# A change to a kernel

A Trainium2 kernel in raw Bass. Each change is traced through the code before it is run; then its result is given, and at the end why.

## The inputs

From the reference program:

~~~python
D_MODEL = 1024
BATCH = 1
SEQ = 512
DEPTH = 2
DEC_BATCH = 1
DEC_SEQ = 32
PAST_LEN = 1024
CHUNK = 64
Q_BLOCK = 128
D_PLE = 256
SB_HEADS = 8
SB_HEAD_DIM = 64
MLA_HEADS = 8
MLA_NOPE = 64
MLA_ROPE = 32
MLA_V = 64
KV_LORA = 128
D_FF = 2816
CONV_W = 3
ROPE_THETA = 10000.0
EPS = 1e-6
SB_W = SB_HEADS * SB_HEAD_DIM
MLA_QW = MLA_HEADS * (MLA_NOPE + MLA_ROPE)
MLA_OW = MLA_HEADS * MLA_V
IN_COLS = 3 * SB_W + MLA_QW + KV_LORA + MLA_ROPE + 2 * D_MODEL
SPLIT_POINTS = (SB_W, 2 * SB_W, 3 * SB_W, 3 * SB_W + MLA_QW, 3 * SB_W + MLA_QW + KV_LORA,
                3 * SB_W + MLA_QW + KV_LORA + MLA_ROPE, 3 * SB_W + MLA_QW + KV_LORA + MLA_ROPE + D_MODEL)
SB_SCALE = SB_HEAD_DIM ** -0.5
MLA_SCALE = (MLA_NOPE + MLA_ROPE) ** -0.5
kernel_name = 'stickbreak_mla_convffn_stream_step'
~~~

The reference program's inputs, by name, type and shape:

~~~text
x_prompt: float32 [1, 512, 1024]
x_sample: float32 [1, 32, 1024]
p_prompt: float32 [2, 1, 512, 256]
p_sample: float32 [2, 1, 32, 256]
cache_sb_k: float32 [2, 1, 1024, 8, 64]
cache_sb_v: float32 [2, 1, 1024, 8, 64]
cache_mla_ckv: float32 [2, 1, 1024, 128]
cache_mla_krope: float32 [2, 1, 1024, 32]
state_ffn_conv: float32 [2, 1, 2, 5632]
w_in: float32 [2, 1024, 4512]
ckv_gain: float32 [2, 128]
w_uk: float32 [2, 128, 8, 64]
w_uv: float32 [2, 128, 8, 64]
w_proj_sb: float32 [2, 512, 1024]
w_proj_mla: float32 [2, 512, 1024]
w_out: float32 [2, 1024, 1024]
g_pre_mix: float32 [2, 1024]
g_post_mix: float32 [2, 1024]
g_pre_ffn: float32 [2, 1024]
g_post_ffn: float32 [2, 1024]
w_up: float32 [2, 1024, 5632]
conv_w: float32 [2, 3, 5632]
conv_b: float32 [2, 5632]
w_down: float32 [2, 2816, 1024]
w_ple_gate: float32 [2, 1024, 1024]
w_ple_proj: float32 [2, 256, 1024]
~~~

## The kernel

This version passes the check below. Parts that the changes do not touch are left out, as marked.

~~~python
from contextlib import ExitStack
import concourse.bass as bass
import numpy as np
from concourse import mybir
F32 = mybir.dt.float32
F32R = mybir.dt.float32r
BF16 = mybir.dt.bfloat16
ALU = mybir.AluOpType
ACT = mybir.ActivationFunctionType
P = 128
DEPTH = 2
D = 1024
KT = D // P
# ... lines 14 to 34 left out
OUT = -1
# ... lines 36 to 80 left out
DOWN_LOWS = ("A11", "S1", "S2", "A12", "S3", "A22")
# ... lines 82 to 101 left out
def build(nc, x_in, p_in, wstream, vec, kc, vc, cct, cc, krc, consts, trig,
          y_out, k_out, v_out, c_out, kr_out, conv_out):
    top = ExitStack()
    with top:
# ... lines 106 to 117 left out
            wsp = sb("wsp", [P, SLOTS, 2, CW], F32R, shared)
        raw = sb("raw", [P, SLOTS, 2, CW])
# ... lines 120 to 182 left out
        DOWN_ON = {"P1": G_B11, "P2": G_B21, "P3": G_B22, "P4": G_T4, "P5": G_T1, "P6": G_T2, "P7": G_T3}
# ... lines 184 to 259 left out
        def ahead(s):
            return AHEAD.get(s, [])
        def after(s):
            return AFTER.get(s, [])
# ... lines 264 to 301 left out
        def block_products(i, j):
            return [("lend", ("P7", i, j)), ("done", ("P1", i, j)), ("lend", ("P5", i, j)), ("done", ("P5", i, j)),
                    ("lend", ("P2", i, j)), ("done", ("P6", i, j)), ("lend", ("P3", i, j)), ("done", ("P2", i, j)),
# ... lines 305 to 375 left out
        ACT_ONLY = {"qr", "rt", "ukt", "sv", "nm", "nmh", "out", "plep", "P1", "P6"}
        DVE_ONLY = {"c", "kr", "v", "ga", "gb", "ya", "yb", "upg", "upv", "P2", "P3", "P4", "P5", "down"}
        def readers(t):
            if t in (("half", 0), ("half", 1)):
                return 0, t[1]
            if t[0] in ("P2", "P4", "P5") and t[1] == OUT:
# ... lines 382 to 397 left out
        def last_tile(c):
# ... lines 399 to 402 left out
            if c in FIRST:
                return "P2", *FIRST[c]
# ... lines 405 to 422 left out
        M_RAW, M_LO = {}, {}
        for j in range(KT):
            for n in ("B", G_T1) if j < NP else ("B", G_T2, G_T3):
                M_RAW[j, n] = M_LO[j, n] = len(M_RAW) + 1
# ... lines 427 to 446 left out
        def down_sums(layer, i, j):
            w, sr = half_k(i) * P, so_raw if i == OUT else s_raw
            p, q = (raw[:, ring_slot(layer, block_chunk(i, m)), 1] for m in BLOCK_PAIRS[i][j])
            return {"S1": sr[:, 0, 1, 0:w], "S2": sr[:, 1, 1, 0:w], "S3": q[:, 0:w], "S4": ukF[:, 1, 0:w],
                    "A11": p[:, 0:w], "A12": p[:, w:2 * w], "A21": q[:, 0:w], "A22": q[:, w:2 * w]}
        def down_parts(layer, i, j, y):
            w, ss = half_k(i) * P, so_s if i == OUT else s_s
            p, q = (wsp[:, ring_slot(layer, block_chunk(i, m)), y] for m in BLOCK_PAIRS[i][j])
            return {"S1": ss[:, 0, y, 0:w], "S2": ss[:, 1, y, 0:w], "S3": q[:, 0:w], "S4": ukT[:, y, 0:w],
                    "A11": p[:, 0:w], "A12": p[:, w:2 * w], "A22": q[:, w:2 * w]}
        DOWN_BY = {"P1": "A11", "P2": "A12", "P3": "S4", "P4": "A22", "P5": "S1", "P6": "S2", "P7": "S3"}
        SUMS = ("S1", "S2", "S3", "S4")
        SUM_STEPS = SUMS + ("S4 low",)
        def sums_made(layer, i, j, n):
            return len(SUM_STEPS) * (layer * len(PAIR_ORDER) + PAIR_ORDER.index((i, j))) + SUM_STEPS.index(n) + 1
        HIGHS = ("A11", "A22") + SUMS
        def highs_made(layer, i, j, n):
            return len(HIGHS) * (layer * len(PAIR_ORDER) + PAIR_ORDER.index((i, j))) + HIGHS.index("A11" if n == "A12" else n) + 1
# ... lines 465 to 477 left out
        names = ("w_hi w_half w_lo p_done act_read dve_read vec_in trig_in act_step dve_step "
# ... lines 479 to 484 left out
                 "mi_raw mi_hi mi_lo conv0 tail_done conv2 gelu_done g_raw g_hi g_lo "
                 "p_hi p_lo").split()
        with ExitStack() as st:
            pre = {n: st.enter_context(nc.semaphore(n)) for n in
                   ("con_in", "late_in", *(f"x_in{k}" for k in range(KT)), "c_in", "y_done0", "y_gate0", "y_raw0", "qr_in", "made", "cast", "x_st", "x_back", "p_in", "conv_st", "squares", "added", "summed", "logs", "roots", "sum_raw", "sum_hi",
# ... lines 490 to 494 left out
            def _(sp_):
# ... lines 496 to 507 left out
                for layer in range(DEPTH):
# ... lines 509 to 554 left out
                    load_to(ST_AT[("out", 5)])
                    sp_.wait_ge(S["mi_raw"], M_RAW[KT - 1, "B"])
                    if layer > 0:
                        sp_.wait_ge(pre["x_st"], 16)
                    x_from = x_dram if layer > 0 else x_in.rearrange("(k p) t -> p k t", p=P)
                    behind = {1: ("out", 3), 2: ("out", 6), 3: ("out", 7), 5: ("pp", 0)}
                    for k in range(KT):
                        if k in behind:
                            load_to(ST_AT[behind[k]])
                        sp_.dma_start(xT[:, k], x_from[:, k]).then_inc(pre["x_back"], 16)
                    load_to(ST_AT[("upg", 0)])
                    sp_.dma_start(mix[:, 0:2, 0:T], p_in[layer].rearrange("(k p) t -> p k t", p=P)).then_inc(pre["p_in"], 16)
                    load_to(ST_AT[("down", LAST, 2)])
                    sp_.wait_ge(S["tail_done"], 2 * FT)
                    sp_.dma_start(conv_out[layer], ctail[:]).then_inc(pre["conv_st"], 16)
                    if layer < DEPTH - 1:
                        load_to(ST_AT[("pleg", 5)])
                        sp_.wait_ge(S["r_mul"], 2 * KT)
                        sp_.wait_ge(S["xn_lo"], 3 * KT)
                        sp_.dma_start(vv[:], vec[layer + 1]).then_inc(SS[layer + 1]["vec_in"], 16)
                        sp_.dma_start(mix[:, 0:2, 0:T], trig.rearrange("p (a t) -> p a t", a=2)).then_inc(SS[layer + 1]["trig_in"], 16)
                    load_to(NST)
                    sp_.wait_ge(pre["conv_st"], 16 * (layer + 1))
                    if layer == DEPTH - 1:
                        for j in range(KT - 1):
                            sp_.wait_ge(S["dve_read"], dread(("pleg", j)))
                            sp_.dma_start(x_dram[:, j], xT[:, j]).then_inc(pre["y_st"], 16)
                        sp_.wait_ge(pre["y_raw0"], 1)
                        sp_.dma_start(x_dram[:, KT - 1, 0:HT], xT[:, KT - 1, 0:HT]).then_inc(pre["y_st"], 16)
                        sp_.wait_ge(S["dve_read"], dread(("pleg", KT - 1)))
                        sp_.dma_start(x_dram[:, KT - 1, HT:T], xT[:, KT - 1, HT:T]).then_inc(pre["y_st"], 16)
                        sp_.wait_ge(pre["y_st"], 16 * (KT + 1))
            @block.gpsimd
            def _(pool):
                for layer in range(DEPTH):
                    S, old = SS[layer], SS[layer - 1]
                    highs = 0
                    PINNED = {("ukuv", 0): ukuv, ("CT", 0): ct_s[0], ("CT", 1): ct_s[1], ("CR", 0): cr_s[0], ("CR", 1): cr_s[1]}
                    for c, ch in enumerate(STREAM):
                        w = chunk_floats(ch)
                        dst = PINNED[ch] if ch in PINNED else wsp[:, ring_slot(layer, ch)]
                        n_raw = layer * NST + c
                        part = raw[:, n_raw % SLOTS, 1, 0:w]
                        if layer == 0 and c == 0:
                            pool.wait_ge(pre["c_in"], 16)
                        else:
                            pool.wait_ge(raw_in[n_raw % SLOTS], 16 * LOADS[n_raw])
                        if layer == 0 and c == 1:
                            pool.wait_ge(S["xn_lo"], KT - 1)
                        if ch == ("CR", 0):
                            pool.wait_ge(S["p_done"], AT[("kv", PAIRS - 1)] + 1)
                        elif ch == ("CR", 1):
                            pool.wait_ge(S["p_done"], AT[("sv", 1)] + 1)
                        elif ch[0] == "CT":
                            pool.wait_ge(S["z_done"], start("m", PAIRS - 1))
                            pool.wait_ge(S["p_done"], AT[("ql", PAIRS - 2)] + 1)
                        elif ch == ("ukuv", 0) and layer > 0:
                            pool.wait_ge(old["dve_read"], dread(("pleg", KT - 1)))
                        if ch in (("upg", 1), ("upv", 1)):
                            pool.wait_ge(S["x_add"], 4 if ch[0] == "upg" else KT)
                        if ch == ("q", 0):
                            if layer == 0:
                                pool.wait_ge(pre["added"], KT - 4)
                            else:
                                pool.wait_ge(S["xn_lo"], KT)
                        if ch == ("pleg", 3):
                            pool.wait_ge(S["x_add"], 2 * KT)
                        if ch in FIRST:
                            continue
# ... lines 624 to 632 stand in the diff
                            pool.wait_ge(pre["cast"], len(CAST) * layer + CAST.index(ch) + 1)
                            if ch not in HALVED:
                                for j in range(4):
                                    f = slice(j * w // 4, (j + 1) * w // 4)
                                    ins = nc.gpsimd.tensor_tensor(dst[:, 1, f], part[:, f], dst[:, 0, f].bitcast(F32), ALU.subtract)
                                ins.then_inc(S["w_lo"], 1)
                                continue
                            for j in range(4):
                                f = slice(j * w // 4, (j + 1) * w // 4)
                                ins = nc.gpsimd.tensor_tensor(dst[:, 1, f], part[:, f], dst[:, 0, f].bitcast(F32), ALU.subtract)
                                if j % 2:
                                    ins.then_inc(S["w_lo" if j == 3 else "w_half"], 1)
                            continue
                        if ch in HALVED:
                            for i in range(2):
                                if layer == 0 and c == 0 and i == 1:
                                    pool.wait_ge(raw_in[0], 16)
                                f = slice(i * w // 2, (i + 1) * w // 2)
                                nc.gpsimd.tensor_copy(dst[:, 0, f], part[:, f]).then_inc(S["w_hi"], 1)
                                highs += 1
                                pool.wait_ge(S["w_hi"], highs)
                                for j in range(2):
                                    f = slice((2 * i + j) * w // 4, (2 * i + j + 1) * w // 4)
                                    ins = nc.gpsimd.tensor_tensor(dst[:, 1, f], part[:, f], dst[:, 0, f].bitcast(F32), ALU.subtract)
                                ins.then_inc(S["w_lo" if i else "w_half"], 1)
                            continue
                        n_hi = 2 if ch in FINE and w == CW else 1
                        for i in range(n_hi):
                            f = slice(i * w // n_hi, (i + 1) * w // n_hi)
                            ins = nc.gpsimd.tensor_copy(dst[:, 0, f], part[:, f])
                        ins.then_inc(S["w_hi"], 1)
                        highs += 1
                        pool.wait_ge(S["w_hi"], highs)
                        n_lo = w // 256 if ch in FINE else 1
                        for i in range(n_lo):
                            f = slice(i * w // n_lo, (i + 1) * w // n_lo)
                            ins = nc.gpsimd.tensor_tensor(dst[:, 1, f], part[:, f], dst[:, 0, f].bitcast(F32), ALU.subtract)
                        ins.then_inc(S["w_lo"], 1)
            @block.scalar
            def _(act):
                act.dma_start(vv[:], vec[0]).then_inc(SS[0]["vec_in"], 16)
                nc.scalar.preload_act_table_set("natural_log_exp_and_others")
                act.wait_ge(SS[0]["vec_in"], 16)
                for k in range(KT):
                    act.wait_ge(pre[f"x_in{k}"], 16)
                    nc.scalar.activation(xn[:, 0, k], xT[:, k], ACT.Copy,
                                         scale=vv[:, V_GPM + k:V_GPM + k + 1]).then_inc(SS[0]["xn_hi"], 1)
                for k in range(KT):
                    nc.scalar.activation(start_sq[k], xT[:, k], ACT.Square).then_inc(pre["squares"], 1)
                act.wait_ge(pre["made"], 1)
                act.wait_ge(pre["summed"], 1)
                nc.scalar.activation(halves(rstd[:]), ps[:, 6:8, 0:HT], ACT.Ln, bias=epsb[:],
                                     scale=1.0 / D).then_inc(pre["logs"], 1)
                act.wait_ge(pre["logs"], 1)
                nc.scalar.activation(rstd[:], rstd[:], ACT.Exp, scale=-0.5).then_inc(pre["roots"], 1)
                x_dram = y_out.rearrange("(k p) t -> p k t", p=P)
                for layer in range(DEPTH):
                    S, old = SS[layer], SS[layer - 1]
                    ac = nc.scalar.activation
                    def tile(t):
                        act.wait_ge(S["p_done"], AT[t] + 1)
                        return ptile(t)
                    def rsqrt(t, n):
                        z = tile(t)
                        r = z if t == ("cn", 0) else halves(rstd[:])
                        ac(r, z, ACT.Ln, bias=epsb[:], scale=1.0 / n).then_inc(S["act_read"], 1)
                        act.wait_ge(S["act_read"], aread(t))
                        ac(r, r, ACT.Exp, scale=-0.5).then_inc(S["rstd_done"], 1)
# ... lines 701 to 944 left out
                            evacuate(t, s)
                        if s > 0 and not weights_first(s):
                            weights_hi(s - 1)
                        if s == NS:
                            nc.scalar.preload_act_table_set("natural_log_exp_and_others")
                        if NS <= s < NU:
                            exponents(s)
                        for t in after(s) + [t for t, i in fills(s) if i == 3]:
                            evacuate(t, s)
                        for t, i in fills(s - 1) if s > 0 else []:
                            if t[0] == "qr" and i == 3:
                                rope_parts(ROPES[t])
                            if t in EARLY and i == 3:
                                gate(t)
                    nc.scalar.preload_act_table_set("sigmoid_and_others")
                    gate(LATE[0])
                    act.wait_ge(S["p_done"], AT[("ol", 0)] + 1)
                    ac(ol_s[:, 0], bank(("ol", 0))[:, 0:2 * P], ACT.Copy).then_inc(S["act_read"], 1)
                    gate(LATE[1])
                    act.wait_ge(S["p_done"], AT[("uvs", 0)] + 1)
                    z = bank(("uvs", 0))
                    for r in range(2):
                        ins = ac(o_ml[64 * r:64 * r + 64, 0, :, SEQ:T],
                                 z[64 * r:64 * r + 64, 0:MH * DEC]
                                 .rearrange("p (t c) -> p t c", t=PAIRS)[:, :, DEC * r:DEC * r + DEC], ACT.Copy)
                    ins.then_inc(S["act_read"], 1)
                    for t in LATE[2:]:
                        gate(t)
                    def mix_high(j):
                        kk = j % NP
                        act.wait_ge(S["mi_raw"], M_RAW[j, "B"])
                        ac(mix_plain(j, 0), m_raw[:, j // NP, kk], ACT.Copy).then_inc(S["mi_hi"], 1)
                        n = G_T1 if j < NP else G_T2
                        act.wait_ge(S["mi_raw"], M_RAW[j, n])
                        ac(mix_part(kk, 0, n), m_keep[:, kk], ACT.Copy).then_inc(S["mi_hi"], 1)
                        if j >= NP:
                            act.wait_ge(S["mi_raw"], M_RAW[j, G_T3])
                            ac(xn[:, 0, 2 * kk + 1], m_raw[:, 0, kk], ACT.Copy).then_inc(S["mi_hi"], 1)
                    def sum_high(i, j, n):
                        if (i, j) != (OUT, 0):
                            act.wait_ge(S["p_done"], AT[({"S1": "P5", "S2": "P6", "S3": "P7", "S4": "P3"}[n], *pair_before(i, j))] + 1)
                        act.wait_ge(pre["sum_raw"], sums_made(layer, i, j, n))
                        ac(down_parts(layer, i, j, 0)[n], down_sums(layer, i, j)[n], ACT.Copy).then_inc(pre["sum_hi"], 1)
                    def plain_high(i, j, names=("A11", "A22")):
                        w = 2 * half_k(i) * P
                        for n, m, f in (("A11", BLOCK_PAIRS[i][j][0], slice(0, w)), ("A22", BLOCK_PAIRS[i][j][1], slice(w // 2, w))):
                            if n not in names:
                                continue
                            slot = ring_slot(layer, block_chunk(i, m))
                            act.wait_ge(raw_in[slot], 16 * LOADS[layer * NST + ST_AT[block_chunk(i, m)]])
                            ac(wsp[:, slot, 0, f], raw[:, slot, 1, f], ACT.Copy).then_inc(pre["sum_hi"], 1)
                    def hand_on(i, j, n, to):
                        act.wait_ge(S["dve_read"], max(dread(o) for o in BEFORE[(to, i, j)]))
                        if i == OUT:
                            act.wait_ge(S["act_read"], max(aread(o) for o in BEFORE[(to, i, j)]))
                        act.wait_ge(S["p_done"], AT[(n, i, j)] + 1)
                        ac(bank((to, i, j))[:, 0:HT], bank(("P7", i, j))[:, 0:HT], ACT.Copy).then_inc(S["act_read"], 1)
                    for n, j in MIXES:
                        if n == "yb":
                            if j == KT - 1:
                                plain_high(OUT, 0)
                                for m in ("S1", "S2"):
                                    sum_high(OUT, 0, m)
                            mix_high(j)
                        elif n in ("ga", "gb"):
                            gate((n, j))
                        if (n, j) in SPLIT_AFTER:
                            cast(SPLIT_AFTER[(n, j)])
                    def keep_product(n, j, m, h=0):
                        act.wait_ge(S["p_done"], AT[(n, OUT, j)] + 1)
                        ac(fT[:, m, h * HT:(h + 1) * HT], bank((n, OUT, j))[:, 0:HT], ACT.Copy).then_inc(S["act_read"], 1)
                    hand_on(OUT, 0, "P1", "P2")
                    sum_high(OUT, 0, "S3")
                    sum_high(OUT, 0, "S4")
                    z = tile(("out", 0))
                    act.wait_ge(S["dve_read"], dread(("yb", KT - 1)))
                    square(0, 0, z)
                    ac(halves(fT[:, 0]), z, ACT.Copy).then_inc(S["act_read"], 1)
                    for j, (a, b) in enumerate(BLOCK_PAIRS[OUT]):
                        more = j < len(BLOCK_PAIRS[OUT]) - 1
                        if j > 0:
                            hand_on(OUT, j, "P1", "P2")
                        if more:
                            plain_high(OUT, j + 1, ("A11",))
                        keep_product("P5", j, a, 1)
                        hand_on(OUT, j, "P6", "P3")
                        if more:
                            plain_high(OUT, j + 1, ("A22",))
                            sum_high(OUT, j + 1, "S1")
                        else:
                            cast(("pp", 0))
                        keep_product("P2", j, a)
                        hand_on(OUT, j, "P7", "P4")
                        if more:
                            sum_high(OUT, j + 1, "S2")
                            sum_high(OUT, j + 1, "S3")
                        act.wait_ge(S["dve_read"], dread(("P3", OUT, j)))
                        act.wait_ge(S["act_read"], aread(("P2", OUT, j)))
                        square(0, 2 * j + 1, fT[:, a])
                        if more:
                            sum_high(OUT, j + 1, "S4")
                        else:
                            cast(("upg", 0))
                        keep_product("P4", j, b)
                        act.wait_ge(S["act_read"], aread(("P4", OUT, j)))
                        square(0, 2 * j + 2, fT[:, b])
                        if j == 1:
                            cast(("out", KT - 1))
                    nc.scalar.preload_act_table_set("natural_log_exp_and_others")
                    z = ptile(("out", KT - 1))
                    act.wait_ge(pre["p_in"], 16 * (layer + 1))
                    for m in range(2):
                        ac(p_s[:, 0, m], mix[:, m, 0:T], ACT.Copy).then_inc(S["p_hi"], 1)
                    for h, part in enumerate((("half", 0), ("out", KT - 1))):
                        act.wait_ge(S["p_done"], AT[part] + 1)
                        square_half(0, h, z[:, h])
                    ac(halves(fT[:, KT - 1]), z, ACT.Copy).then_inc(S["act_read"], 1)
                    rsqrt_halves(0)
                    ple_tile(0)
                    for j in range(KT):
                        act.wait_ge(S["x_add"], j + 1)
                        ac(xn[:, 0, j], xT[:, j], ACT.Copy, scale=vv[:, V_GPF + j:V_GPF + j + 1]).then_inc(S["xn_hi"], 1)
                        if j == 0:
                            ple_tile(1)
                            ple_tile(2)
                            continue
                        if j == 1:
                            ple_tile(3)
                            ac(sq[0], xT[:, 0], ACT.Square).then_inc(S["sq2_done"], 1)
                        if j - 2 - j % 2 in PAIRED:
                            act.wait_ge(pre["added"], pairs_added(layer, j - 2 - j % 2))
                        elif j >= 2:
                            act.wait_ge(S["sq2_sum"], squares_read(j - 2))
                        ac(sq[j % 2], xT[:, j], ACT.Square).then_inc(S["sq2_done"], 1)
                    rsqrt(("nm", 2), D)
                    def u_tile(t):
                        v, j = t[0] == "upv", t[1]
                        f, n = j + FT * v, 2 * j + v
                        e = uext[v]
                        act.wait_ge(S["dve_read"], dread(t))
                        ac(e[:, 2 + SEQ:4 + SEQ], vv[:, V_ST + 2 * f:V_ST + 2 * f + 2], ACT.Copy).then_inc(S["act_step"], 1)
                        at_end = mix[:, 0:6].rearrange("p a b -> p (a b)")[:, (T + 4) * v + SEQ:(T + 4) * v + SEQ + 4 + 2 * DEC]
                        ac(ctail[:, f].rearrange("p (a b) -> p a b", a=2),
                           at_end.rearrange("p (a b) -> p a b", a=2)[:, :, 0:2], ACT.Copy).then_inc(S["tail_done"], 1)
                        act.wait_ge(S["act_step"], n + 1)
                        if v and j > 0:
# ... lines 1091 to 1119 left out
                    for i in range(len(FFN_PARTS)):
                        end, covered = _run(i)[-1], i + 1 < len(FFN_PARTS)
                        for j in _run(i):
                            if j == end and covered:
                                plain_high(i, 0)
                                for n in ("S1", "S2", "S3"):
                                    sum_high(i, 0, n)
                            u_tile(("upg", j))
                            if j == end and covered:
                                sum_high(i, 0, "S4")
                            if j == end and covered:
                                hand_on(i, 0, "P1", "P2")
# ... lines 1132 to 1134 left out
                            if j == end and covered:
                                hand_on(i, 0, "P6", "P3")
                                plain_high(i, 1)
                                sum_high(i, 1, "S1")
                                sum_high(i, 1, "S2")
                                hand_on(i, 0, "P7", "P4")
                                sum_high(i, 1, "S3")
                            g_high(j)
                            if j == end and covered:
                                sum_high(i, 1, "S4")
                        for j in range(1, NP) if covered else ():
                            hand_on(i, j, "P1", "P2")
                            if j < NP - 1:
                                plain_high(i, j + 1)
                            hand_on(i, j, "P6", "P3")
                            if j < NP - 1:
                                sum_high(i, j + 1, "S1")
                                sum_high(i, j + 1, "S2")
                                sum_high(i, j + 1, "S3")
                            hand_on(i, j, "P7", "P4")
                            if j < NP - 1:
                                sum_high(i, j + 1, "S4")
# ... lines 1157 to 1201 left out
            def _(dve):
# ... lines 1203 to 1219 left out
                for layer in range(DEPTH):
# ... lines 1221 to 1257 left out
                    def gate_tile(t):
# ... lines 1259 to 1264 left out
                        if t in MIXES:
                            dve.wait_ge(S["mi_raw"], M_RAW[t[1] - 4, "B"])
# ... lines 1267 to 1474 left out
                            weights_lo(s - 1)
                        if s < NS:
                            for t in after(s):
                                evacuate(t)
                            products(s)
                        elif s < NU:
                            normalise(s)
                        for t in (after(s) if s >= NS else []) + [t for t, i in fills(s) if i == 3]:
                            evacuate(t)
                        for t, i in fills(s - 1) if s > 0 else []:
                            if t[0] == "qr" and i == 3:
                                rope_low(ROPES[t])
                    def weight_sum(i, j, n):
                        if n == "S1":
                            for m in BLOCK_PAIRS[i][j]:
                                c = block_chunk(i, m)
                                dve.wait_ge(raw_in[ring_slot(layer, c)], 16 * LOADS[layer * NST + ST_AT[c]])
                        if (i, j) == (OUT, 0) and n == "S1":
                            dve.wait_ge(S["p_done"], AT[("ya", KT - 1)] + 1)
                        elif (i, j) != (OUT, 0) and n != "S3":
                            dve.wait_ge(S["p_done"], AT[({"S1": "P5", "S2": "P6", "S4": "P3"}[n], *pair_before(i, j))] + 1)
                        if n in ("S2", "S4"):
                            dve.wait_ge(pre["sum_raw"], sums_made(layer, i, j, "S1" if n == "S2" else "S3"))
                        a = down_sums(layer, i, j)
                        x, y = {"S1": ("A21", "A22"), "S2": ("S1", "A11"), "S3": ("A11", "A21"), "S4": ("A12", "S2")}[n]
                        v.scalar_tensor_tensor(a[n], a[x], 1.0, a[y], ALU.mult, ALU.add if n == "S1" else ALU.subtract).then_inc(pre["sum_raw"], 1)
                    def last_low(i, j):
                        dve.wait_ge(pre["sum_hi"], highs_made(layer, i, j, "S4"))
                        a = down_sums(layer, i, j)["S4"]
                        v.scalar_tensor_tensor(down_parts(layer, i, j, 1)["S4"], a, 1.0, down_parts(layer, i, j, 0)["S4"].bitcast(F32),
                                               ALU.mult, ALU.subtract).then_inc(pre["sum_raw"], 1)
                    def collect(i, n, j, places, new):
                        t = (n, i, j)
                        dve.wait_ge(S["p_done"], AT[t] + 1)
                        if n == "P7":
                            dve.wait_ge(S["act_read"], aread(t))
                        for m, h in places:
                            f, z = fT[:, m, h * HT:(h + 1) * HT], bank(t)[:, 0:HT]
                            if i in (OUT, 0) and new:
                                ins = v.tensor_copy(f, z)
                            else:
                                ins = v.tensor_tensor(f, z, f, ALU.add)
                        ins.then_inc(S["dve_read"], 1)
                    def gated_a(j):
                        t, g = ("ya", j), gate_at(("ga", j))
                        dve.wait_ge(S["sig"], GATES.index(("ga", j)) + 1)
                        dve.wait_ge(S["p_done"], AT[t] + 1)
                        v.tensor_tensor(halves(g), ptile(t), halves(g), ALU.mult).then_inc(S["dve_read"], 1)
                    def gated_b(j):
                        t = ("yb", j)
                        dve.wait_ge(S["sig"], GATES.index(("gb", j)) + 1)
                        dve.wait_ge(S["p_done"], AT[t] + 1)
                        v.tensor_tensor(halves(tmp[1]), ptile(t), halves(gate_at(("gb", j))), ALU.mult).then_inc(S["dve_read"], 1)
                        dve.wait_ge(S["dve_read"], dread(t))
                        kk, x = j % NP, m_raw[:, j // NP, j % NP]
                        v.tensor_tensor(x, tmp[1], gate_at(("ga", j)), ALU.add).then_inc(S["mi_raw"], 1)
                        dve.wait_ge(S["mi_raw"], M_RAW[j, "B"])
                        sub = v.scalar_tensor_tensor
                        if j < NP:
                            sub(m_keep[:, kk], x[:, HT:T], 1.0, x[:, 0:HT], ALU.mult, ALU.subtract).then_inc(S["mi_raw"], 1)
                        else:
                            sub(m_keep[:, kk], x[:, HT:T], 1.0, m_keep[:, kk], ALU.mult, ALU.subtract).then_inc(S["mi_raw"], 1)
                        y = m_raw[:, 0, kk]
                        def other_raws():
                            dve.wait_ge(S["mi_raw"], M_RAW[j, G_T2])
                            sub(y[:, 0:HT], x[:, 0:HT], 1.0, m_keep[:, kk], ALU.mult, ALU.subtract)
                            sub(y[:, HT:T], x[:, HT:T], 1.0, y[:, HT:T], ALU.mult, ALU.subtract).then_inc(S["mi_raw"], 1)
                        if NP <= j < KT - 1:
                            other_raws()
                        dve.wait_ge(S["mi_hi"], M_LO[j, "B"])
                        lo(mix_plain(j, 1), x, mix_plain(j, 0), "mi_lo")
                        if j == KT - 1:
                            weight_sum(OUT, 0, "S3")
                            weight_sum(OUT, 0, "S4")
                            other_raws()
                        n = G_T1 if j < NP else G_T2
                        dve.wait_ge(S["mi_hi"], M_LO[j, n])
                        lo(mix_part(kk, 1, n), m_keep[:, kk], mix_part(kk, 0, n), "mi_lo")
                        if j == KT - 1:
                            gated_c(j)
                    def gated_c(j):
                        kk = j % NP
                        if j >= NP:
                            dve.wait_ge(S["mi_hi"], M_LO[j, G_T3])
                            lo(xn[:, 1, 2 * kk + 1], m_raw[:, 0, kk], xn[:, 0, 2 * kk + 1], "mi_lo")
                    gated_a(0)
                    dve.wait_ge(S["act_read"], aread(("ol", 0)))
                    lo(ol_s[:, 1], bank(("ol", 0))[:, 0:2 * P], ol_s[:, 0], "dve_read")
                    dve.wait_ge(S["act_read"], aread(("uvs", 0)))
                    z = bank(("uvs", 0))
                    for r in range(2):
                        lo(o_ml[64 * r:64 * r + 64, 1, :, SEQ:T],
                           z[64 * r:64 * r + 64, 0:MH * DEC]
                           .rearrange("p (t c) -> p t c", t=PAIRS)[:, :, DEC * r:DEC * r + DEC],
                           o_ml[64 * r:64 * r + 64, 0, :, SEQ:T], "dve_read" if r else None)
                    gated_a(1)
                    for n, j in MIXES:
                        if n == "ya":
                            gated_a(j)
                            gated_c(j - 1)
                            if j == KT - 1:
                                for m in ("S1", "S2"):
                                    weight_sum(OUT, 0, m)
                        elif n == "yb":
                            gated_b(j)
                        else:
                            gate_tile((n, j))
                    last_low(OUT, 0)
                    def join_products(n, j, m, five):
                        t = (n, OUT, j)
                        dve.wait_ge(S["p_done"], AT[t] + 1)
                        dve.wait_ge(S["act_read"], aread(t if n == "P7" else ("P5", OUT, j)))
                        v.tensor_tensor(fT[:, m, HT:T], bank(t)[:, 0:HT], fT[:, five, HT:T], ALU.add).then_inc(S["dve_read"], 1)
                    for j, (a, b) in enumerate(BLOCK_PAIRS[OUT]):
                        more = j < len(BLOCK_PAIRS[OUT]) - 1
                        if more:
                            for n in ("S1", "S2", "S3"):
                                weight_sum(OUT, j + 1, n)
                        for m in (2 * j - 1, 2 * j) if j > 0 else (0,):
                            add_squares(0, m)
                        join_products("P7", j, b, a)
                        join_products("P3", j, a, a)
                        if more:
                            weight_sum(OUT, j + 1, "S4")
                            last_low(OUT, j + 1)
                    add_squares(0, KT - 3)
                    add_squares(0, KT - 2)
                    for j in range(2):
                        dve.wait_ge(S["p_hi"], j + 1)
                        lo(p_s[:, 1, j], mix[:, j, 0:T], p_s[:, 0, j], "p_lo")
                    dve.wait_ge(S["p_lo"], PLE // P)
                    v.memset(mix[:, 0:2, 0:2], 0.0).then_inc(S["zeroed"], 1)
                    def residual(gain, which, n0, last, then):
                        def low(j):
                            dve.wait_ge(S["xn_hi"], n0 + KT + j + 1)
                            if then is None:
                                lo(xn[:, 1, j], xT[:, j], xn[:, 0, j], "xn_lo")
                            else:
                                lo(xn[:, 1, j], xT[:, j], xn[:, 0, j], "xn_lo", vv[:, then + j:then + j + 1])
                        def add_pair(k):
                            dve.wait_ge(S["sq2_done"], k + 2)
                            last_one = k == PAIRED[-1]
                            if k != PAIRED[0] and not last_one:
                                dve.wait_ge(S["sq2_sum"], squares_read(k - 2))
                            v.tensor_tensor(sq[1] if last_one else acc[:], sq[0], sq[1], ALU.add).then_inc(pre["added"], 1)
                        dve.wait_ge(S["rstd_done"], which)
                        dve.wait_ge(pre["x_back"], 16 * KT * (layer + 1))
                        dve.wait_ge(S["act_read" if last[0] == "out" else "dve_read"], (aread if last[0] == "out" else dread)(last))
                        for j in range(KT):
                            if j >= 2:
                                dve.wait_ge(S["x_add"], n0 + j - 1)
                            v.scalar_tensor_tensor(halves(tmp[j % 2]), halves(fT[:, j]), vv[:, gain + j:gain + j + 1],
                                                   halves(rstd[:]) if which == 2 else ptile(("nm", which - 1)),
                                                   ALU.mult, ALU.mult).then_inc(S["r_mul"], 1)
                            dve.wait_ge(S["r_mul"], n0 + j + 1)
                            v.tensor_tensor(xT[:, j], xT[:, j], tmp[j % 2], ALU.add).then_inc(S["x_add"], 1)
                            if j > 0:
                                low(j - 1)
                            if which == 2 and j - 2 in PAIRED:
                                add_pair(j - 2)
                        low(KT - 1)
                        if which == 2:
                            add_pair(PAIRED[-1])
                    residual(V_GQM, 2, 0, ("out", KT - 1), V_GPF)
                    def u_tile(t):
                        w, n = t[0] == "upv", 2 * t[1] + (t[0] == "upv")
                        e, z = uext[w], ptile(t)
                        dve.wait_ge(S["p_done"], AT[t] + 1)
                        if n >= 2:
                            dve.wait_ge(S["conv2"], n - 1)
                            dve.wait_ge(S["tail_done"], n - 1)
                        v.tensor_tensor(e[:, 2:2 + HT], z[:, 0], rstd[:, 0:HT], ALU.mult)
                        v.tensor_tensor(e[:, 2 + HT:2 + SEQ], z[:, 1, 0:SEQ - HT], rstd[:, HT:SEQ], ALU.mult)
                        v.tensor_tensor(e[:, 4 + SEQ:4 + T], z[:, 1, SEQ - HT:HT], rstd[:, SEQ:T], ALU.mult).then_inc(S["dve_read"], 1)
# ... lines 1649 to 1656 left out
                    def product(j):
# ... lines 1658 to 1663 left out
                        if k == 0 and i > 0:
                            weight_sum(i - 1, 1, "S4")
# ... lines 1666 to 1699 left out
                    for i in range(len(FFN_PARTS)):
                        end = _run(i)[-1]
                        for j in _run(i):
                            if j == end and i < LAST:
                                for n in ("S1", "S2", "S3"):
                                    weight_sum(i, 0, n)
# ... lines 1706 to 1709 left out
                            if j == end and i < LAST:
                                weight_sum(i, 0, "S4")
# ... lines 1712 to 1714 left out
                            if ahead_of_taps:
# ... lines 1716 to 1719 left out
                                for n in ("S1", "S2", "S3"):
                                    weight_sum(i, 1, n)
# ... lines 1722 to 1735 left out
                        for j in range(NP if i < LAST else 0):
                            if i > 0:
                                dve.wait_ge(S["dve_read"], dread(("P4", i - 1, j)))
                            if j == 1:
                                for n in ("S1", "S2", "S3"):
                                    weight_sum(i, 2, n)
# ... lines 1742 to 1744 left out
                            elif 1 < j < NP - 1:
                                for n in ("S1", "S2", "S3"):
                                    weight_sum(i, j + 1, n)
                            dve.wait_ge(S["dve_read"], dread(("P5", i, j)))
                            collect(i, "P2", j, ((j, 0),), True)
                            collect(i, "P7", j, ((j + NP, 1),), False)
                            collect(i, "P3", j, ((j, 1),), False)
                            if 0 < j < NP - 1:
                                weight_sum(i, j + 1, "S4")
# ... lines 1754 to 1788 left out
            def _(pe):
# ... lines 1790 to 1792 left out
                for layer in range(DEPTH):
# ... lines 1794 to 2162 left out
                    def down_product(n, i, j, ks=None):
                        t, h = (n, i, j), half_k(i)
                        ks = range(h) if ks is None else ks
                        opens = n in ("P1", "P5")
                        w = [down_parts(layer, i, j, x)[DOWN_BY[n]] for x in range(2)]
                        z = bank(("P7", i, j) if n in ("P1", "P6") else t)[:, 0:HT]
                        if ks[0] == 0:
                            if n == "P3":
                                pe.wait_ge(pre["sum_raw"], sums_made(layer, i, j, "S4 low"))
                            else:
                                pe.wait_ge(S["w_lo"], down_lows(i, j, DOWN_BY[n]))
                            if n == "P1":
# ... lines 2175 to 2181 left out
                            else:
                                pe.wait_ge(S["act_read"], aread(({"P6": "P1", "P2": "P1", "P7": "P6", "P3": "P6", "P4": "P7"}[n], i, j)))
                        for k in ks:
                            g = k + (0 if opens else h)
                            if j == 0 and i == OUT:
                                block = {G_B11: "B", G_B21: "B", G_B22: "B", G_T4: G_T3}
                                pe.wait_ge(S["mi_lo"], M_LO[g, block[DOWN_ON[n]] if DOWN_ON[n] in block else DOWN_ON[n]])
# ... lines 2189 to 2200 left out
                    for k in range(KT):
                        if k == KT - 1:
                            down_product("P1", OUT, 0)
                        split(t, k, k == 0)
                        pe.wait_ge(S["mi_lo"], M_LO[k, "B"])
# ... lines 2206 to 2210 left out
                    for j in range(len(BLOCK_PAIRS[OUT])):
                        for n in ("P1", "P5", "P6", "P2", "P7", "P3", "P4")[j == 0:]:
# ... lines 2213 to 2243 left out
                    for i in range(len(FFN_PARTS)):
                        for t in [(n, j) for j in _run(i) for n in ("upg", "upv")][3 if i == 0 else 0:]:
                            project(t, t, xn, KT)
                        for j in range(NP if i < LAST else 0):
                            down_product("P1", i, j)
                            down_product("P5", i, j)
                            down_product("P6", i, j)
                            down_product("P2", i, j)
# ... lines 2252 to 2424 left out
~~~

## The check

Each version is built for the chip and then run in the instruction-level simulator with its race detector on. The run must end, and the outputs must be finite and agree with the reference within bounds. A version can fail by a data race, a semaphore race, a deadlock, NaN or inf, wrong values, a read of memory that it has not written, or a refusal by the build. The simulator fills memory that was never written with NaN and refuses most reads of bytes that still belong to an earlier tile. The race detector takes semaphore waits and drains, with what follows from them, as order. Queue order serves between TensorE's matmuls and transposes, except in the row-tile case below; on another engine it does not order a compute instruction's write after an earlier compute instruction's read, whatever the distance. It also counts as data races, when nothing orders them, two engines on one PSUM bank and 32-partition quadrant, reads included; two matmuls from different row tiles of one tiling mode into one bank and quadrant; and two Pool instructions in which different Q7 cores both read or both write the same 16 partitions, the cores being counted from each operand's start partition. A wait on an engine's compute instruction covers its earlier compute instructions. Most reads of SBUF or PSUM bytes last written under another tensor's name are refused, padding included.

## Change 1, to the kernel above

~~~diff
--- before.py
+++ after.py
@@ -624,9 +624,11 @@
                         if ch in SECOND:
                             i, j = SECOND[ch]
                             hi, lo, whole_sum = down_parts(layer, i, j, 0), down_parts(layer, i, j, 1), down_sums(layer, i, j)
+                            if (i, j) == (OUT, 0):
+                                pool.wait_ge(S["mi_lo"], M_LO[KT - 1, "B"])
                             for n in DOWN_LOWS:
                                 pool.wait_ge(pre["sum_hi"], highs_made(layer, i, j, n))
-                                pool.wait_ge(pre["sum_raw"], sums_made(layer, i, j, {"A11": "S3", "S1": "S2", "S3": "S3", "A22": "S1"}.get(n, "S4")))
+                                pool.wait_ge(pre["sum_raw"], sums_made(layer, i, j, {"A11": "S2" if (i, j) == (OUT, 0) else "S3", "S1": "S2", "S3": "S3", "A22": "S1"}.get(n, "S4")))
                                 nc.gpsimd.tensor_tensor(lo[n], whole_sum[n], hi[n].bitcast(F32), ALU.subtract).then_inc(S["w_lo"], 1)
                             continue
                         if ch in CAST:
~~~

### Trace

1. The diff, hunk by hunk.
 - Hunk line A: in Pool's `if ch in SECOND:` branch, for `(i, j) == (OUT, 0)` only, it adds `pool.wait_ge(S["mi_lo"], M_LO[KT - 1, "B"])` before the six lows.
 - Hunk line B: for the same pair, the `sum_raw` threshold ahead of the `A11` low falls from `S3` to `S2`. No buffer, bank, shape or increment changes.

2. Thresholds. `sums_made` counts five steps a pair: S1=1, S2=2, S3=3, S4=4, "S4 low"=5, plus 5 × the pair's place. If (OUT, 0) is first in `PAIR_ORDER`, layer 0 gives `A11` a wait of 2 where it was 3; layer 1 adds the layer offset to both. For a middle pair such as (OUT, 1) the expression still gives `S3`. In `DOWN_LOWS` order, (OUT, 0) now waits on S2, S2, S4, S4, S3, S1; after the third wait the last three are already met.

3. Does the `A11` low need S3's result? `down_sums` gives `A11` as `p[:, 0:w]`, in `raw[:, slot p, 1]`. For OUT, `half_k(i)` is not printed, but the slice is the same in `down_sums` and `down_parts`. S3 is `{"S3": ("A11", "A21")}` and writes `q[:, 0:w]`. The low reads raw `p` and the high in `wsp[:, slot p, 0]`, and writes `wsp[:, slot p, 1]`. S3 only reads raw `p`, beside another read, and writes the other chunk's raw slot. The early low therefore takes final bytes and overlaps nothing S3 writes.

4. Who writes the high it reads? ACT's `plain_high(OUT, 0)` writes `wsp[:, slot, 0, f]` and increments `sum_hi`; `highs_made(..., "A11")` is the first of six counts. ACT makes A11, A22, S1, S2, S3, S4 in that order, which is `HIGHS`. The unchanged wait on `sum_hi` orders the read.

5. Is `wsp` slot p, part 1, free of earlier PE reads? Pool takes `raw_in` for both chunks of the pair: the FIRST chunk's wait stands before `if ch in FIRST: continue`. The load guard inside `load_to` is left out. The change leaves those waits alone, however, and whatever S3 used to add must be sought on DVE.

6. What did the S3 wait cover besides S3 itself? In `gated_b(KT - 1)` the order is `lo(mix_plain(j, 1), x, mix_plain(j, 0), "mi_lo")`, then `weight_sum(OUT, 0, "S3")`. For (OUT, 0) and S3, `weight_sum` takes none of its waits: the `raw_in` loop and the `p_done` of `ya` are for S1, and the `sum_raw` one is for S2 and S4. So S3 brought in no order beyond DVE's instructions up to that `mi_lo` low. The new wait is on exactly that low, and a wait on an engine's compute instruction covers its earlier compute instructions. The covered set loses S3 alone.

7. Is the `mi_lo` number met by that low? `M_LO` numbers each j as B, G_T1 for j < NP, and B, G_T2, G_T3 from NP on. DVE issues B and then G_T1 or G_T2; G_T3 of j − 1 comes in `gated_c(j - 1)` after `gated_a(j)`, before `gated_b(j)`, as the numbering needs. At j = KT − 1 B precedes G_T2 and the last G_T3. All printed increments are DVE's, and PE already waits on `M_LO[k, "B"]`. No competing incrementer appears, so no semaphore race is seen.

8. Could the wait deadlock? Pool formerly waited for S3, which DVE issues after this same low, so anything DVE needs before the low was already needed before S3. The earlier Pool chunks are issued before the branch either way. No new cycle forms.

9. Consumers. `down_product` for P1 waits `w_lo` with `down_lows(i, j, "A11")`; the count and order of `w_lo` increments are unchanged. P1 can now start before S3 ends. It reads `wsp` A11 and the mixes and writes the P7 bank, while S3 touches only raw. DVE's read of the last `yb` PSUM tile precedes the `mi_lo` low, so the transitive order P1 could have had through Pool remains. Some of P1's own bank waits are left out but are unaltered. P6 and P2 wait on later `w_lo` values, behind S4.

10. Engine rules. The low has SBUF operands only, on all 128 partitions from 0, so each Q7 core keeps its own 16 partitions. Overlap with S3 may block on the port pair VectorE and GpSimd share; the Trainium skill's SBUF page makes that an exclusive lock, a delay rather than a fault.

11. Weighing. The riskiest new access is the `A11` low running beside S3, with P1 behind it. It closes on `a[x], a[y]` = A11, A21 into `q[:, 0:w]`, and on the added `mi_lo` wait that keeps all earlier DVE order. The unseen lines are untouched. The forecast is a pass.

Verdict before the run: it passes the check (chance of passing: 94 in 100).

### Result

The version failed with a data race.

~~~text
RaceCondition: Single-core race (core 0)
WRITE(wsp) without proper synchronization with prior op READ(raw) which is DVE instruction #462, but this WRITE is only synchronized with DVE instructions through #461.
Prior Instruction I-7097 : DVE TensorScalarPtr out=[dt.float32@raw_set+1024:[[8192, 128], [1, 512]]] in=[dt.float32@raw_set+7168:[[8192, 128], [1, 512]], 1, dt.float32@raw_set+1024:[[8192, 128], [1, 512]]] op0=AluOpType.mult reverse0=False op1=AluOpType.subtract reverse1=False apply_transpose=False is_tensor_scalar_addr=False is_scalar_tensor_tensor=True is_tensor_tensor_scan=False negate_second_output=False  update:S[sum_raw]++1
Current Instruction I-1212 :  PL TensorTensor wait:S[sum_raw]>=2 out=[dt.float32r@wsp_set+7168:[[8192, 128], [1, 512]]] in=[dt.float32@raw_set+7168:[[8192, 128], [1, 512]], dt.float32@wsp_set+6144:[[8192, 128], [1, 512]]] op=AluOpType.subtract  update:S[w_lo_0]++1
~~~

## Why change 1 failed

Another version passed the same check. Against the failing version:

~~~diff
--- before.py
+++ after.py
@@ -628,7 +628,7 @@
                                 pool.wait_ge(S["mi_lo"], M_LO[KT - 1, "B"])
                             for n in DOWN_LOWS:
                                 pool.wait_ge(pre["sum_hi"], highs_made(layer, i, j, n))
-                                pool.wait_ge(pre["sum_raw"], sums_made(layer, i, j, {"A11": "S2" if (i, j) == (OUT, 0) else "S3", "S1": "S2", "S3": "S3", "A22": "S1"}.get(n, "S4")))
+                                pool.wait_ge(pre["sum_raw"], sums_made(layer, i, j, {"A11": "S3", "S1": "S2", "S3": "S3", "A22": "S1"}.get(n, "S4")))
                                 nc.gpsimd.tensor_tensor(lo[n], whole_sum[n], hi[n].bitcast(F32), ALU.subtract).then_inc(S["w_lo"], 1)
                             continue
                         if ch in CAST:
@@ -1015,9 +1015,9 @@
                     def keep_product(n, j, m, h=0):
                         act.wait_ge(S["p_done"], AT[(n, OUT, j)] + 1)
                         ac(fT[:, m, h * HT:(h + 1) * HT], bank((n, OUT, j))[:, 0:HT], ACT.Copy).then_inc(S["act_read"], 1)
-                    hand_on(OUT, 0, "P1", "P2")
                     sum_high(OUT, 0, "S3")
                     sum_high(OUT, 0, "S4")
+                    hand_on(OUT, 0, "P1", "P2")
                     z = tile(("out", 0))
                     act.wait_ge(S["dve_read"], dread(("yb", KT - 1)))
                     square(0, 0, z)
@@ -1546,7 +1546,6 @@
                         dve.wait_ge(S["mi_hi"], M_LO[j, "B"])
                         lo(mix_plain(j, 1), x, mix_plain(j, 0), "mi_lo")
                         if j == KT - 1:
-                            weight_sum(OUT, 0, "S3")
                             weight_sum(OUT, 0, "S4")
                             other_raws()
                         n = G_T1 if j < NP else G_T2
@@ -1575,7 +1574,7 @@
                             gated_a(j)
                             gated_c(j - 1)
                             if j == KT - 1:
-                                for m in ("S1", "S2"):
+                                for m in ("S1", "S2", "S3"):
                                     weight_sum(OUT, 0, m)
                         elif n == "yb":
                             gated_b(j)
~~~

The message's rule decides this: a write over bytes that another engine reads must be ordered after that read. `wsp` and `raw` occupy the same bytes. The message gives the low's output as `wsp_set+7168` and its raw input as `raw_set+7168`, same strides. So `lo["A11"]` in `wsp[:, slot, 1]` overwrites raw `A11` in place.

Among DVE's sums, raw `A11` has two readers, S2 (`"S2": ("S1", "A11")`) and S3 (`"S3": ("A11", "A21")`). ACT's `plain_high` reads it too, and the unchanged `sum_hi` wait covers that. The old wait for S3 kept the overwrite behind the last of the sums that read raw `A11`. The change lets it go at `sum_raw>=2`, which is S2, plus the `mi_lo` low. In `gated_b(KT - 1)` DVE issues S3 directly after that low. Pool is therefore ordered through #461 (likely that low), while S3, #462, still reads offset 7168 and writes 1024.

Hunk 1 restores the S3 threshold and is a cure by itself. Hunks 3 and 4 move S3 ahead of the `mi_lo` low, so the added `mi_lo` wait would cover it too; neither half alone was run.

A chip can be harmed: the Trainium skill's overview calls unsynchronised access by independent engines a real hazard. If Pool went first, S3 would subtract from the low residue of `A11` and give a wrong weight sum (not run).

The trace in hindsight. Step 3 went wrong: "S3 only reads raw `p`, beside another read, and writes the other chunk's raw slot. The early low therefore takes final bytes and overlaps nothing S3 writes." It tested S3's write and assumed `wsp` and `raw` were separate memory, so it never set the low's write against S3's read. Step 6 then wrote off the loss of "S3 alone". Step 9's "S3 touches only raw" and step 10's "a delay rather than a fault" repeat the assumption, and step 11 closes on the same lines.

The printed code pointed to the overlay. `wsp` is made with `shared`, both tensors are `[P, SLOTS, 2, CW]`, both use the same slot, and raw data sits only in part 1, where lows go. The old thresholds are each raw's last reader among the sums: `A11` S3, `S1` S2, `A22` S1, and S4 for `S2` and `A12`. S3, which no sum reads, waits only for itself. The counts of steps 2 and 7 hold.

To carry over. When a wait threshold ahead of an in-place or overlaid write is lowered, list every reader of the old bytes and check that the waits ahead of the write still cover each of them. Buffers under two names with the same shape and slot index should be tested for overlay first.
